# A change to a kernel

A Trainium2 kernel in Tile. Each change is traced through the code before it is run; then its result is given, and at the end why.

## The inputs

From the reference program:

~~~python
D_MODEL = 1024
BATCH = 1
SEQ = 256
DEPTH = 1
CTX_LEN = 256
GRID_W = 64
F_GROUPS = 4
F_GROUP_DIM = 128
F_DIM = F_GROUPS * F_GROUP_DIM
NQK_HEADS = 4
NV_HEADS = 8
DK = 128
DV = 128
QK_DIM = NQK_HEADS * DK
V_DIM = NV_HEADS * DV
QKV_DIM = 2 * QK_DIM + V_DIM
CONV_K = 3
CHUNK = 64
BETA_OFF = QKV_DIM
A_OFF = BETA_OFF + 2 * NV_HEADS
GDN_IN_COLS = A_OFF + 2 * NV_HEADS
Z_OFF = GDN_IN_COLS
F_OFF = Z_OFF + V_DIM
GA_OFF = F_OFF + F_DIM
GB_OFF = GA_OFF + D_MODEL
IN_COLS = GB_OFF + D_MODEL
N_EXPERTS = 32
TOP_K = 4
D_EXPERT = D_MODEL
SWIGLU_ALPHA = 1.702
SWIGLU_LIMIT = 7.0
MOE_BLOCK = 128
EPS = 1e-6
kernel_name = 'hybrid_fnet_gdn_moe_dit_block'
_drawn_inputs = setup_inputs
def setup_inputs(seed: int = 0) -> dict:
    key = jax.random.key(seed)
    ks = jax.random.split(key, 32)
    D = D_MODEL
    nrm = lambda k, shape, s: jax.random.normal(k, shape, jnp.float32) * s
    dt = jnp.exp(jax.random.uniform(ks[11], (DEPTH, 2, NV_HEADS), jnp.float32, math.log(1e-3), math.log(1e-1)))
    return {
        'x': nrm(ks[0], (BATCH, SEQ, D), 1.0),
        'c': nrm(ks[1], (BATCH, D), 1.0),
        'ctx': nrm(ks[2], (BATCH, CTX_LEN, D), 1.0),
        'c_ctx': nrm(ks[3], (D,), 1.0),
        'w_mod': nrm(ks[4], (DEPTH, D, 6 * D), 0.5 * D ** -0.5),
        'b_mod': nrm(ks[5], (DEPTH, 6 * D), 0.02),
        'norm1_g': 1.0 + nrm(ks[6], (DEPTH, D), 0.05),
        'norm2_g': 1.0 + nrm(ks[7], (DEPTH, D), 0.05),
        'w_in': nrm(ks[8], (DEPTH, D, IN_COLS), D ** -0.5),
        'conv_w': nrm(ks[9], (DEPTH, CONV_K, CONV_K, QKV_DIM), 1.0 / CONV_K),
        'a_log': jnp.log(jax.random.uniform(ks[10], (DEPTH, 2, NV_HEADS), jnp.float32, 1.0, 16.0)),
        'dt_bias': dt + jnp.log(-jnp.expm1(-dt)),
        'gdn_norm_g': 1.0 + nrm(ks[12], (DEPTH, DV), 0.05),
        'w_fourier_out': nrm(ks[13], (DEPTH, F_DIM, D), F_DIM ** -0.5),
        'w_gdn_out': nrm(ks[14], (DEPTH, V_DIM, D), V_DIM ** -0.5),
        'w_merge_out': nrm(ks[15], (DEPTH, D, D), D ** -0.5),
        'w_router': nrm(ks[16], (DEPTH, D, N_EXPERTS), D ** -0.5),
        'b_router': nrm(ks[17], (DEPTH, N_EXPERTS), 0.01),
        'w_gate': nrm(ks[18], (DEPTH, N_EXPERTS, D, D_EXPERT), D ** -0.5),
        'b_gate': nrm(ks[19], (DEPTH, N_EXPERTS, D_EXPERT), 0.01),
        'w_up': nrm(ks[20], (DEPTH, N_EXPERTS, D, D_EXPERT), D ** -0.5),
        'b_up': nrm(ks[21], (DEPTH, N_EXPERTS, D_EXPERT), 0.01),
        'w_down': nrm(ks[22], (DEPTH, N_EXPERTS, D_EXPERT, D), D_EXPERT ** -0.5),
        'b_down': nrm(ks[23], (DEPTH, N_EXPERTS, D), 0.01),
        'final_norm_g': 1.0 + nrm(ks[24], (D,), 0.05),
    }
def setup_inputs(seed=0):
    import zlib
    import numpy as np
    out = dict(_drawn_inputs(seed))
    spreads = {}
    factors = {'ctx': 4.506,
     'c_ctx': 5.917,
     'norm1_g': 3.125,
     'gdn_norm_g': 6.589,
     'b_router': 40.194,
     'b_gate': 64.0,
     'b_up': 64.0,
     'b_down': 64.0,
     'norm2_g': 6.104}
    for name, (base, spread) in spreads.items():
        noise = np.random.default_rng([zlib.crc32(name.encode()), seed]).standard_normal(out[name].shape)
        drawn = base * np.exp(spread * noise) if base else spread * noise
        out[name] = __import__('jax').numpy.asarray(drawn.astype(out[name].dtype))
    for name, factor in factors.items():
        out[name] = (out[name] * factor).astype(out[name].dtype)
    return out
~~~

## The kernel

This version passes the check below. Parts that the changes do not touch are left out, as marked.

~~~python
from contextlib import ExitStack
import numpy as np
import concourse.bass as bass
import concourse.tile as tile
from concourse import mybir
from concourse._compat import with_exitstack
F32 = mybir.dt.float32
U32 = mybir.dt.uint32
AF = mybir.ActivationFunctionType
ALU = mybir.AluOpType
AX = mybir.AxisListType
PSUM = bass.MemoryType.PSUM
D = 1024
EPS = 1e-6
DK = 128
NE = 32
CAP = 64
NPG = 16
KOFF, QOFF, VOFF, BOFF, ZOFF, FOFF, GAOFF, GBOFF = 512, 0, 1024, 2048, 2080, 3104, 3616, 4640
_C = {}
_o = 0
for _n, _w in (("ident", 128), ("mle", 128), ("mge", 128), ("mgt", 128), ("mlt", 128), ("par0", 128), ("par1", 128),
               ("cgt", 64), ("clt", 64), ("cle", 64), ("cge", 64), ("sel", 32), ("before", 128), ("ones", 128),
               ("iota", 64), ("cl", 1024), ("cc", 128), ("sc", 128)):
    _C[_n] = (_o, _w)
    _o += _w
NCST = _o
NEARLY = _C["cl"][0]
def _constants():
    a = np.zeros((128, NCST), np.float32)
    def put(n, v):
        o, w = _C[n]
        a[:, o:o + w] = v
    t = np.arange(128)[:, None]
    i = np.arange(128)[None, :]
    same = (t // 64) == (i // 64)
    put("ident", t == i)
    put("mle", same & (t <= i))
    put("mge", same & (t >= i))
    put("mgt", same & (t > i))
    put("mlt", same & (t < i))
    put("par0", np.broadcast_to(t < 64, (128, 128)))
    put("par1", np.broadcast_to(t >= 64, (128, 128)))
    j = np.arange(64)[None, :]
    tl = t % 64
    put("cgt", tl > j)
    put("clt", tl < j)
    put("cle", tl <= j)
    put("cge", tl >= j)
    put("sel", (t % 32) == np.arange(32)[None, :])
    put("before", t < i)
    put("ones", 1.0)
    put("iota", np.broadcast_to(j, (128, 64)))
    pos = np.arange(256)
    ang = 2.0 * np.pi * ((pos[:, None] * pos[None, :]) % 256) / 256.0
    cs = np.concatenate([np.cos(ang), np.sin(ang)], axis=1) / 16.0
    put("cl", cs.reshape(2, 128, 512).transpose(1, 0, 2).reshape(128, 1024))
    ang = 2.0 * np.pi * ((t * i) % 128) / 128.0
    put("cc", np.cos(ang) / np.sqrt(128.0))
    put("sc", -np.sin(ang) / np.sqrt(128.0))
    return a
@with_exitstack
def hybrid_block(es: ExitStack, tc: tile.TileContext, cst, x, c, ctx, c_ctx, w_mod, b_mod, norm1_g, norm2_g, w_in,
                 conv_w, a_log, dt_bias, gdn_norm_g, w_fourier_out, w_gdn_out, w_merge_out, w_router, b_router,
                 w_gate, b_gate, w_up, b_up, w_down, b_down, final_norm_g, out, dbg=None, upto=99):
    nc = tc.nc
    V, A, G, PE, SP = nc.vector, nc.scalar, nc.gpsimd, nc.tensor, nc.sync
    mm = PE.matmul
    cp = es.enter_context(tc.tile_pool(name="cp", bufs=1))
    pg = es.enter_context(tc.tile_pool(name="pg", bufs=NPG))
    t1 = es.enter_context(ExitStack())
    tmp = t1.enter_context(tc.tile_pool(name="tmp", bufs=2))
    ps = t1.enter_context(tc.tile_pool(name="ps", bufs=1, space=PSUM))
    _nb = {"pj": 2, "tp": 2, "sc": 4}
    def P(tag):
        return ps.tile([128, 512], F32, name="ps_" + tag, tag=tag, bufs=_nb[tag])
    def T(tag, bufs=2, n=512):
        return tmp.tile([128, n], F32, name=tag, tag=tag, bufs=bufs)
    def page(name):
        return pg.tile([128, 2048], F32, name=name, tag="pg")
    def load(src, name, eng=None):
        t_ = page(name)
        n = src.shape[1]
        (eng or SP).dma_start(out=t_.rearrange("p (a b) -> p a b", a=n), in_=src)
        return t_.rearrange("p (a b) -> p a b", a=n)
    def kview(w):
        return w.rearrange("(k p) n -> p k n", p=128)
    x0_pg = load(x[0].rearrange("(t p) d -> p t d", p=128), "x0_pg")
    ctx_pg = load(ctx[0].rearrange("(t p) d -> p t d", p=128), "ctx_pg")
    rows_a = T("vT", 2)[:, 0:128]
    rows_b = T("vT", 2)[0:56, 0:128]
    cw_rows = conv_w[0].rearrange("a b (j p) -> (a b j) p", p=128)
    A.dma_start(out=rows_b[16:24, :], in_=c[0].rearrange("(k p) -> k p", p=128))
    A.dma_start(out=rows_b[24:32, :], in_=c_ctx.rearrange("(k p) -> k p", p=128))
    A.dma_start(out=rows_b[32:40, :], in_=norm1_g[0].rearrange("(k p) -> k p", p=128))
    A.dma_start(out=rows_b[40:56, :], in_=b_mod[0, 0:2048].rearrange("(k p) -> k p", p=128))
    A.dma_start(out=rows_b[0:16, :], in_=cw_rows[128:144])
    cs = cp.tile([128, NEARLY], F32, name="cs")
    A.dma_start(out=cs, in_=cst[:, 0:NEARLY])
    A.dma_start(out=rows_a, in_=cw_rows[0:128])
    wm = [load(w_mod[0, k * 128:(k + 1) * 128, 0:2048].rearrange("p (a n) -> p a n", a=4), "wm") for k in range(8)]
    def C(n):
        o, w = _C[n]
        return cs[:, o:o + w]
    ident = C("ident")
    alog_b = cp.tile([128, 16], F32, name="alog_b")
    dtb_b = cp.tile([128, 16], F32, name="dtb_b")
    gng_b = cp.tile([128, 128], F32, name="gng_b")
    A.dma_start(out=alog_b, in_=a_log.rearrange("l d h -> l (d h)").broadcast_to([128, 16]))
    A.dma_start(out=dtb_b, in_=dt_bias.rearrange("l d h -> l (d h)").broadcast_to([128, 16]))
    A.dma_start(out=gng_b, in_=gdn_norm_g.broadcast_to([128, 128]))
    wba = cp.tile([128, 8, 32], F32, name="wba")
    A.dma_start(out=wba, in_=kview(w_in[0])[:, :, BOFF:BOFF + 32])
    wr = cp.tile([128, 8, 32], F32, name="wr")
    A.dma_start(out=wr, in_=kview(w_router[0]))
    def win(off, name):
        return [load(kview(w_in[0])[:, 4 * i:4 * i + 4, off:off + 512], name) for i in range(2)]
    colv = cp.tile([128, 184], F32, name="colv")
    p = P("tp")
    PE.transpose(p[:, 128:184], rows_b, ident[:56, :56])
    PE.transpose(p[:, 0:128], rows_a, ident)
    V.tensor_copy(colv, p[:, 0:184])
    def cw(tap, j):
        o = tap * 16 + j
        return colv[:, o:o + 1]
    scT = cp.tile([128, 8, 32], F32, name="scT")
    V.memset(scT, 0.0)
    A.activation(scT[:, :, 0:2], colv[:, 144:160].rearrange("p (s k) -> p k s", s=2), AF.Silu)
    pm = P("sc")
    for k in range(8):
        for j in range(4):
            mm(pm[32 * j:32 * j + 32, :], scT[:, k, :], wm[k][:, j, :], start=(k == 0), stop=(k == 7))
    mrow = T("mg", 3)
    A.copy(mrow, pm)
    pt = P("tp")
    for q in range(4):
        PE.transpose(pt[:, q * 128:(q + 1) * 128], mrow[:, q * 128:(q + 1) * 128], ident)
    sh1 = cp.tile([128, 8, 2], F32, name="sh1")
    a1 = cp.tile([128, 8, 2], F32, name="a1")
    ptv = pt.rearrange("p (cc w jj m) -> p w jj cc m", cc=4, w=2, jj=2)
    for w, dst in ((0, sh1), (1, a1)):
        V.tensor_tensor(out=dst.rearrange("p (jj cc) s -> p jj cc s", jj=2), in0=ptv[:, w, :, :, 0:2],
                        in1=colv[:, 168 + 8 * w:176 + 8 * w].rearrange("p (jj cc s) -> p jj cc s", jj=2, s=1).broadcast_to([128, 2, 4, 2]),
                        op=ALU.add)
    V.scalar_tensor_tensor(out=a1, in0=a1, scalar=1.0, in1=colv[:, 160:168].rearrange("p (k s) -> p k s", s=1).broadcast_to([128, 8, 2]),
                           op0=ALU.add, op1=ALU.mult)
    mh = cp.tile([128, 16], F32, name="mh")
    V.memset(mh, -0.5)
    ss = cp.tile([128, 4], F32, name="ss")
# ... lines 150 to 154 left out
    rstd = cp.tile([128, 4], F32, name="rstd")
    V.tensor_scalar(ss, ss, 1.0 / D, EPS, op0=ALU.mult, op1=ALU.add)
    G.tensor_tensor(out=rstd, in0=ss, in1=mh[:, 0:4], op=ALU.pow)
    xn = [page("xnc").rearrange("p (t d) -> p t d", t=2), page("xnx").rearrange("p (t d) -> p t d", t=2)]
# ... lines 159 to 161 left out
    uT = [page("uT0").rearrange("p (k t) -> p k t", k=4), page("uT1").rearrange("p (k t) -> p k t", k=4)]
    def u(k):
        return uT[k // 4][:, k % 4, :]
    for k in range(8):
        p = P("tp")
        for s in range(2):
            for t in range(2):
                PE.transpose(p[:, (2 * s + t) * 128:(2 * s + t + 1) * 128], xn[s][:, t, k * 128:(k + 1) * 128], ident)
        for s in range(2):
            m = 1 - s
            if k % 2 == 0:
                A.activation(u(k)[:, 256 * s:256 * s + 256], p[:, 256 * s:256 * s + 256], AF.Identity,
                             bias=sh1[:, k, m:m + 1], scale=a1[:, k, m:m + 1])
            else:
                V.tensor_scalar(u(k)[:, 256 * s:256 * s + 256], p[:, 256 * s:256 * s + 256], a1[:, k, m:m + 1],
                                sh1[:, k, m:m + 1], op0=ALU.mult, op1=ALU.add)
    if dbg:
        dbg("uT0", uT[0]); dbg("uT1", uT[1])
    if upto <= 1:
        return
    p = P("sc")
    for k in range(8):
        j = k % 4
        mm(p[32 * j:32 * j + 32, :], wba[:, k, :], u(k), start=(k < 4), stop=(k >= 4))
    bap = T("mg", 3)
    A.copy(bap, p)
    p = P("sc")
    for t in range(4):
        mm(p[:, t * 32:(t + 1) * 32], bap[:, t * 128:(t + 1) * 128], C("sel"), start=True, stop=True)
    ba = cp.tile([128, 4, 32], F32, name="ba")
    V.tensor_copy(ba, p[:, 0:128].rearrange("p (t n) -> p t n", t=4))
    def sm(name, *shape):
        return cp.tile([128, *shape], F32, name=name)
# ... lines 195 to 199 left out
    zz = sm("zz", 4, 16)
    V.tensor_tensor(out=zz, in0=ba[:, :, 16:32], in1=dtb_b.rearrange("p (o n) -> p o n", o=1).broadcast_to([128, 4, 16]), op=ALU.add)
    e1 = sm("e1", 4, 16)
    A.activation(e1, zz, AF.Abs)
    A.activation(e1, e1, AF.Exp, scale=-1.0)
# ... lines 205 to 207 left out
    A.activation(lnw, w1, AF.Ln)
    V.scalar_tensor_tensor(out=e1, in0=w1, scalar=-1.0, in1=e1, op0=ALU.add, op1=ALU.subtract)
    V.reciprocal(w1, w1)
    V.tensor_mul(e1, e1, w1)
    V.tensor_sub(lnw, lnw, e1)
    V.scalar_tensor_tensor(out=zz, in0=zz, scalar=0.0, in1=lnw, op0=ALU.max, op1=ALU.add)
    nea = sm("nea", 16)
    A.activation(nea, alog_b, AF.Exp)
    lg = sm("lg", 4, 16)
    V.scalar_tensor_tensor(out=lg, in0=zz, scalar=-1.0, in1=nea.rearrange("p (o n) -> p o n", o=1).broadcast_to([128, 4, 16]),
                           op0=ALU.mult, op1=ALU.mult)
    p = P("sc")
    for d in range(2):
        r = lg[:, :, 8 * d:8 * d + 8]
        mm(p[:, 32 * d:32 * d + 32], C("mle" if d == 0 else "mge"), r, start=True, stop=True)
        mm(p[:, 64 + 32 * d:96 + 32 * d], C("mgt" if d == 0 else "mlt"), r, start=True, stop=True)
        mm(p[:, 128 + 64 * d:192 + 64 * d], C("par0" if d == 0 else "par1"), lg, start=True, stop=True)
    ex = sm("ex", 256)
    A.activation(ex, p[:, 0:256], AF.Exp)
    egc = ex[:, 0:64].rearrange("p (d t h) -> p d t h", d=2, t=4)
    erest = ex[:, 64:128].rearrange("p (d t h) -> p d t h", d=2, t=4)
    ege = ex[:, 128:256].rearrange("p (q t n) -> p q t n", q=2, t=4)
    def conv(raw, has_ctx, j, dst):
        w_ = 512 if has_ctx else 256
        o = 256 if has_ctx else 0
        acc = T("acc", 3)
        A.activation(acc[:, :w_], raw[:, :w_], AF.Copy, scale=cw(4, j))
        def tap(ov, iv, wap):
            V.scalar_tensor_tensor(out=ov, in0=iv, scalar=wap, in1=ov, op0=ALU.mult, op1=ALU.add)
        if has_ctx:
            tap(acc[:, 1:256], raw[:, 0:255], cw(3, j))
# ... lines 239 to 241 left out
        for dr in (-1, 0, 1):
            for dc in (-1, 0, 1):
                if dr == 0 and dc == 0:
                    continue
                r0, r1 = max(0, -dr), min(4, 4 - dr)
# ... lines 247 to 251 left out
    for h in range(4):
        p = P("pj")
        for k in range(8):
            mm(p, wk[k // 4][:, k % 4, h * 128:(h + 1) * 128], u(k), start=(k == 0), stop=(k == 7))
        conv(p, True, 4 + h, kT[:, h, :])
    ktok = page("ktok").rearrange("p (t n) -> p t n", t=4)
    ssk = sm("ssk", 16)
    for t in range(4):
        p = P("tp")
        for h in range(4):
            PE.transpose(p[:, h * 128:(h + 1) * 128], kT[:, h, t * 128:(t + 1) * 128], ident)
        A.copy(ktok[:, t, :], p)
        sq = T("bv", 2, 1024)[:, 0:512]
        G.tensor_tensor(out=sq, in0=ktok[:, t, :], in1=ktok[:, t, :], op=ALU.mult)
        V.tensor_reduce(out=ssk[:, 4 * t:4 * t + 4], in_=sq.rearrange("p (h n) -> p h n", h=4), axis=AX.X, op=ALU.add)
# ... lines 267 to 274 left out
        V.tensor_tensor(out=bn[:, d].rearrange("p t (h o) -> p t h o", o=2),
                        in0=beta[:, :, 8 * d:8 * d + 8].rearrange("p t (h o) -> p t h o", o=2), in1=nkb, op=ALU.mult)
        V.tensor_tensor(out=bn2[:, d].rearrange("p t (h o) -> p t h o", o=2),
                        in0=bn[:, d].rearrange("p t (h o) -> p t h o", o=2), in1=nkb, op=ALU.mult)
    V.scalar_tensor_tensor(out=cf, in0=bn2, scalar=-1.0, in1=egc, op0=ALU.mult, op1=ALU.mult)
# ... lines 280 to 288 left out
    if dbg:
        dbg("kT", kT); dbg("lg", lg); dbg("beta", beta); dbg("nk", nk); dbg("ex", ex); dbg("mix", mix)
    def bc3(ap, a, b):
        return ap.rearrange("p (o n) -> p o n", o=1).broadcast_to([128, a, b])
    kkm = page("kkm").rearrange("p (d m n) -> p d m n", d=2, n=64)
    for t2 in range(2):
# ... lines 295 to 301 left out
        for d in range(2):
            V.tensor_tensor(out=kkm[:, d, 8 * t2:8 * t2 + 8, :], in0=p.rearrange("p (m n) -> p m n", n=64),
                            in1=bc3(C("cgt" if d == 0 else "clt"), 8, 64), op=ALU.mult)
    def decay(t, d, lhs, col):
        r = T("rr", 2)
        G.tensor_tensor(out=r.rearrange("p (h n) -> p h n", h=8),
                        in0=lg[:, t, 8 * d:8 * d + 8].rearrange("p (h o) -> p h o", o=1).broadcast_to([128, 8, 64]),
                        in1=bc3(C(col), 8, 64), op=ALU.mult)
        e = P("sc")
        mm(e, C(lhs), r, start=True, stop=True)
        dd = T("ye", 2)
        A.activation(dd, e, AF.Exp)
        return dd.rearrange("p (g o n) -> p g o n", g=4, o=2)
# ... lines 315 to 353 left out
        V.tensor_tensor(out=qm.rearrange("p (m n) -> p m n", n=64), in0=p.rearrange("p (m n) -> p m n", n=64),
                        in1=bc3(C("cle" if d == 0 else "cge"), 8, 64), op=ALU.mult)
# ... lines 356 to 451 left out
    A.dma_start(out=dft, in_=cst[:, NEARLY:NCST])
# ... lines 453 to 471 left out
    S = None
    for s in range(2):
        for n in range(4):
# ... lines 475 to 478 left out
            R = [slice(64 * hf[d], 64 * hf[d] + 64) for d in range(2)]
# ... lines 480 to 484 left out
            Sn = None if last else tmp.tile([128, 2, 1024], F32, name="S", tag="S", bufs=2)
            for g in range(2):
# ... lines 487 to 512 left out
                if not last:
                    for d in range(2):
# ... lines 515 to 519 left out
                        if first:
                            A.copy(Sn[:, d, 512 * g:512 * g + 512], p)
                        else:
                            for hl in range(4):
                                h = 4 * g + hl
                                V.scalar_tensor_tensor(out=Sn[:, d, h * 128:h * 128 + 128], in0=S[:, d, h * 128:h * 128 + 128],
                                                       scalar=ege[:, hf[d], ti[d], 8 * d + h:8 * d + h + 1], in1=p[:, hl * 128:hl * 128 + 128],
                                                       op0=ALU.mult, op1=ALU.add)
                if s == 1:
                    p = P("sc")
                    for hl in range(4):
                        h = 4 * g + hl
                        for d in range(2):
                            mm(p[R[d], hl * 128:hl * 128 + 128], qk[R[d], d, ch[d] // 2, h, :], ysb[R[d], hl * 128:hl * 128 + 128], start=True, stop=True)
                    isb = T("isb", 2)
                    A.copy(isb, p)
                    p = P("sc")
                    for kl in range(2):
                        kh = 2 * g + kl
                        for d in range(2):
                            o = (ti[d] - 2) * 128 + 64 * hf[d]
                            mm(p[R[d], 256 * kl:256 * kl + 256], qT[:, kh, o:o + 64], S[:, d, kh * 256:kh * 256 + 256], start=True, stop=True)
                    for hl in range(4):
                        h = 4 * g + hl
                        V.scalar_tensor_tensor(out=o_st[n // 2][:, n % 2, h * 128:h * 128 + 128], in0=p[:, hl * 128:hl * 128 + 128],
                                               scalar=mix[:, 3, st, h:h + 1], in1=isb[:, hl * 128:hl * 128 + 128], op0=ALU.mult, op1=ALU.add)
            S = Sn
            if dbg and st == 3:
                dbg("S4", S)
    if upto <= 5:
        return
    gab = [page("gab0").rearrange("p (j t) -> p j t", j=4), page("gab1").rearrange("p (j t) -> p j t", j=4)]
    for g in range(2):
        wga = win(GAOFF + 512 * g, "wga")
        wgb = win(GBOFF + 512 * g, "wgb")
        for j in range(4):
            p = P("pj")
            for b, w in enumerate((wga, wgb)):
                for k in range(8):
                    mm(p[:, 256 * b:256 * b + 256], w[k // 4][:, k % 4, j * 128:(j + 1) * 128], u(k)[:, 256:512], start=(k == 0), stop=(k == 7))
            A.activation(gab[g][:, j, :], p, AF.Sigmoid)
    mrow2 = []
    for b in range(2):
# ... lines 563 to 566 left out
        A.dma_start(out=br[0:128:32, :], in_=b_mod[0, o:o + 2048].rearrange("(j n) -> j n", j=4))
# ... lines 568 to 571 left out
        mr = T("isb", 2)
        V.tensor_tensor(out=mr, in0=pm, in1=br, op=ALU.add)
        mrow2.append(mr)
    mod_a = page("mod_a").rearrange("p (a n) -> p a n", a=2)
# ... lines 576 to 580 left out
    n2b = T("bv", 2, 1024)
    A.dma_start(out=n2b, in_=norm2_g.broadcast_to([128, 1024]))
    V.scalar_tensor_tensor(out=a2b, in0=a2b, scalar=1.0, in1=n2b, op0=ALU.add, op1=ALU.mult)
    if dbg:
        dbg("mod_a", mod_a); dbg("mod_b", mod_b)
    oo = page("oo").rearrange("p (t v) -> p t v", t=2)
    ms = sm("ms", 2, 8)
    for t in range(2):
        for hh in range(2):
            r = slice(64 * hh, 64 * hh + 64)
            nf, nb = 2 * t + hh, 3 - 2 * t - hh
            V.tensor_tensor(out=oo[r, t, :], in0=o_st[nf // 2][r, nf % 2, :], in1=o_st[nb // 2][r, nb % 2, :], op=ALU.add)
        for h in range(8):
            junk = T("bv", 2, 1024)
            A.activation(junk[:, 0:128], oo[:, t, h * 128:(h + 1) * 128], AF.Square, accum_out=ms[:, t, h:h + 1])
    V.scalar_tensor_tensor(out=ms.rearrange("p t (h o) -> p (t h) o", o=2), in0=ms.rearrange("p t (h o) -> p (t h) o", o=2), scalar=1.0 / DK,
                           in1=epsn.rearrange("p t (h o) -> p (t h) o", o=1).broadcast_to([128, 8, 2]), op0=ALU.mult, op1=ALU.add)
    G.tensor_tensor(out=ms.rearrange("p t h -> p (t h)"), in0=ms.rearrange("p t h -> p (t h)"), in1=mh, op=ALU.pow)
    if dbg:
        dbg("oo", oo)
    ybT = page("ybT").rearrange("p (k t) -> p k t", k=8)
    for t in range(2):
# ... lines 603 to 605 left out
        for hq in range(2):
            p = P("tp")
            for hl in range(4):
                h = 4 * hq + hl
                PE.transpose(p[:, hl * 128:(hl + 1) * 128], oo[:, t, h * 128:(h + 1) * 128], ident)
            A.copy(ybT[:, 4 * hq:4 * hq + 4, t * 128:(t + 1) * 128], p.rearrange("p (k n) -> p k n", k=4))
    wfo = [load(kview(w_fourier_out[0])[:, 2 * i:2 * i + 2, :], "wfo") for i in range(2)]
    wgo = [load(kview(w_gdn_out[0])[:, 2 * i:2 * i + 2, :], "wgo") for i in range(4)]
    mT = page("mT").rearrange("p (k t) -> p k t", k=8)
    for j in range(8):
# ... lines 616 to 621 left out
        V.tensor_tensor(out=mg, in0=p, in1=gab[j // 4][:, j % 4, :], op=ALU.mult)
        G.tensor_tensor(out=mT[:, j, :], in0=mg[:, 0:256], in1=mg[:, 256:512], op=ALU.add)
    wmo = [load(kview(w_merge_out[0])[:, 2 * i:2 * i + 2, :], "wmo") for i in range(4)]
    x_pg = load(x[0].rearrange("(t p) d -> p t d", p=128), "x_pg")
    ss2 = sm("ss2", 2)
    for t in range(2):
        for g in range(2):
# ... lines 629 to 632 left out
            V.tensor_tensor(out=mg, in0=p, in1=g1b[:, 512 * g:512 * g + 512], op=ALU.mult)
            V.tensor_tensor(out=x_pg[:, t, 512 * g:512 * g + 512], in0=x_pg[:, t, 512 * g:512 * g + 512], in1=mg, op=ALU.add)
    if dbg:
        dbg("x1", x_pg)
    h2 = page("h2").rearrange("p (t d) -> p t d", t=2)
    for t in range(2):
        junk = T("bv", 2, 1024)
        A.activation(junk, x_pg[:, t, :], AF.Square, accum_out=ss2[:, t:t + 1])
        V.tensor_scalar(ss2[:, t:t + 1], ss2[:, t:t + 1], 1.0 / D, EPS, op0=ALU.mult, op1=ALU.add)
        G.tensor_tensor(out=ss2[:, t:t + 1], in0=ss2[:, t:t + 1], in1=mh[:, 0:1], op=ALU.pow)
        V.scalar_tensor_tensor(out=h2[:, t, :], in0=x_pg[:, t, :], scalar=ss2[:, t:t + 1], in1=a2b, op0=ALU.mult, op1=ALU.mult)
        V.tensor_tensor(out=h2[:, t, :], in0=h2[:, t, :], in1=sh2b, op=ALU.add)
    h2T = page("h2T").rearrange("p (k t) -> p k t", k=8)
    for t in range(2):
        for kq in range(2):
            p = P("tp")
            for kl in range(4):
                PE.transpose(p[:, kl * 128:(kl + 1) * 128], h2[:, t, (4 * kq + kl) * 128:(4 * kq + kl + 1) * 128], ident)
            A.copy(h2T[:, 4 * kq:4 * kq + 4, t * 128:(t + 1) * 128], p.rearrange("p (k n) -> p k n", k=4))
    p = P("sc")
    for k in range(8):
        j = k % 4
        mm(p[32 * j:32 * j + 32, 0:256], wr[:, k, :], h2T[:, k, :], start=(k < 4), stop=(k >= 4))
    lp = T("mg", 3)
    A.copy(lp[:, 0:256], p[:, 0:256])
    p = P("sc")
    for t in range(2):
        mm(p[:, t * 32:(t + 1) * 32], lp[:, t * 128:(t + 1) * 128], C("sel"), start=True, stop=True)
    brb = sm("brb", 32)
    A.dma_start(out=brb, in_=b_router.broadcast_to([128, 32]))
    lo = sm("lo", 2, 32)
    V.tensor_tensor(out=lo, in0=p[:, 0:64].rearrange("p (t n) -> p t n", t=2), in1=bc3(brb, 2, 32), op=ALU.add)
    m8 = sm("m8", 2, 8)
    ix = cp.tile([128, 2, 8], U32, name="ix")
    ixf = sm("ixf", 2, 8)
    et = sm("et", 2, 4)
    sw = sm("sw", 2)
    msk = sm("msk", 2, 32)
    wt = sm("wt", 2, 32)
    nmx = sm("nmx", 2)
    hot = sm("hot", 4, 32)
    hw = sm("hw", 4, 32)
    iota = C("iota")
    for t in range(2):
        V.max(m8[:, t, :], lo[:, t, :])
        V.max_index(ix[:, t, :], m8[:, t, :], lo[:, t, :])
        V.tensor_copy(ixf[:, t, :], ix[:, t, :])
        V.tensor_scalar_mul(nmx[:, t:t + 1], m8[:, t, 0:1], -1.0)
        A.activation(et[:, t, :], m8[:, t, 0:4], AF.Exp, bias=nmx[:, t:t + 1], accum_out=sw[:, t:t + 1])
        V.reciprocal(sw[:, t:t + 1], sw[:, t:t + 1])
        V.tensor_scalar_mul(et[:, t, :], et[:, t, :], sw[:, t:t + 1])
        V.tensor_tensor(out=hot, in0=bc3(iota[:, 0:32], 4, 32), in1=ixf[:, t, 0:4].rearrange("p (h o) -> p h o", o=1).broadcast_to([128, 4, 32]),
                        op=ALU.is_equal)
        V.tensor_tensor(out=hw, in0=hot, in1=et[:, t, :].rearrange("p (h o) -> p h o", o=1).broadcast_to([128, 4, 32]), op=ALU.mult)
        V.tensor_reduce(out=msk[:, t, :], in_=hot.rearrange("p q e -> p e q"), axis=AX.X, op=ALU.add)
        V.tensor_reduce(out=wt[:, t, :], in_=hw.rearrange("p q e -> p e q"), axis=AX.X, op=ALU.add)
    p = P("sc")
    mm(p[:, 0:32], C("before"), msk[:, 0, :], start=True, stop=True)
    mm(p[:, 32:64], C("before"), msk[:, 1, :], start=True, stop=False)
    mm(p[:, 32:64], C("ones"), msk[:, 0, :], start=False, stop=True)
    posm = sm("posm", 2, 32)
    V.scalar_tensor_tensor(out=posm, in0=p[:, 0:64].rearrange("p (t n) -> p t n", t=2), scalar=1.0, in1=msk, op0=ALU.add, op1=ALU.mult)
    V.tensor_scalar_add(posm, posm, -1.0)
    if dbg:
        dbg("h2", h2); dbg("lo", lo); dbg("wt", wt); dbg("posm", posm)
    if upto <= 6:
        return
    t1.close()
    tmp = es.enter_context(tc.tile_pool(name="tmp2", bufs=2, reuse_waits="tile"))
    ps2 = es.enter_context(tc.tile_pool(name="ps2", bufs=1, space=PSUM, reuse_waits="tile"))
    _nb2 = {"gu": 3, "dn": 1, "tp": 2, "st": 2}
    def Q(tag):
        return ps2.tile([128, 512], F32, name="ps_" + tag, tag=tag, bufs=_nb2[tag])
    bias = tmp.tile([96, 1024], F32, name="bias", bufs=1)
    A.dma_start(out=bias[0:32, :], in_=b_gate[0])
    A.dma_start(out=bias[32:64, :], in_=b_up[0])
    A.dma_start(out=bias[64:96, :], in_=b_down[0])
    fng = tmp.tile([128, 1024], F32, name="fng", bufs=1)
    A.dma_start(out=fng, in_=final_norm_g.rearrange("(o n) -> o n", o=1).broadcast_to([128, 1024]))
    acc = page("acc").rearrange("p (t d) -> p t d", t=2)
    wpad = T("oh", 2)
    V.memset(wpad, 0.0)
    wpv = wpad.rearrange("p (t n) -> p t n", n=128)
    for t in range(2):
        V.tensor_copy(wpv[:, t, 64:96], wt[:, t, :])
    p = Q("tp")
    for t in range(2):
        PE.transpose(p[:, t * 128:(t + 1) * 128], wpv[:, t, :], ident)
    wT0 = T("ow", 2)
    A.copy(wT0[:, 0:256], p[:, 0:256])
    for t in range(2):
        for g in range(2):
            p = Q("st")
            mm(p, wT0[64:96, t * 128:(t + 1) * 128], bias[64:96, 512 * g:512 * g + 512], start=True, stop=True)
            V.tensor_copy(acc[:, t, 512 * g:512 * g + 512], p)
    def prep(j):
        oh = T("oh", 2)
        ohv = oh[:, 0:256].rearrange("p (t e n) -> p t e n", t=2, e=2)
        V.tensor_tensor(out=ohv, in0=iota.rearrange("p (a b n) -> p a b n", a=1, b=1).broadcast_to([128, 2, 2, 64]),
                        in1=posm[:, :, 2 * j:2 * j + 2].rearrange("p t (e o) -> p t e o", o=1).broadcast_to([128, 2, 2, 64]), op=ALU.is_equal)
        ow = T("ow", 2)
        owv = ow[:, 0:512].rearrange("p (t e b n) -> p t e b n", t=2, e=2, b=2)
        for b in range(2):
            G.tensor_tensor(out=owv[:, :, :, b, :], in0=ohv,
                            in1=wt[:, :, 2 * j:2 * j + 2].rearrange("p t (e o) -> p t e o", o=1).broadcast_to([128, 2, 2, 64]), op=ALU.mult)
        xg = T("xg", 2, 1024).rearrange("p (k n) -> p k n", k=8)
        for kq in range(2):
            p = Q("tp")
            for kl in range(4):
                k = 4 * kq + kl
                for t in range(2):
                    mm(p[:, kl * 128:(kl + 1) * 128], h2[:, t, k * 128:(k + 1) * 128], oh[:, 128 * t:128 * t + 128], start=(t == 0), stop=(t == 1))
            A.copy(xg[:, 4 * kq:4 * kq + 4, :], p.rearrange("p (k n) -> p k n", k=4))
        wT = T("wT", 2).rearrange("p (e n) -> p e n", e=2)
        p = Q("tp")
        for e in range(2):
            for t in range(2):
                PE.transpose(p[:, (2 * e + t) * 128:(2 * e + t + 1) * 128], ow[:, 256 * t + 128 * e:256 * t + 128 * e + 128], ident)
        A.copy(wT, p.rearrange("p (e n) -> p e n", e=2))
        return xg, wT
    def wload(w, e, name):
        return [load(kview(w[0, e])[:, 2 * i:2 * i + 2, :], name) for i in range(4)]
    def gate_up(e, xg):
        el = e % 2
        wg = wload(w_gate, e, "wg")
        wu = wload(w_up, e, "wu")
        pp = []
        for b, w in enumerate((wg, wu)):
            p = Q("gu")
            oneh = ident[32 * b:32 * b + 32, 32 * b + e:32 * b + e + 1].broadcast_to([32, 64])
            for g in range(2):
                mm(p[64 * g:64 * g + 64, :], oneh, bias[32 * b:32 * b + 32, 512 * g:512 * g + 512], start=True, stop=False)
            for k in range(8):
                for g in range(2):
                    mm(p[64 * g:64 * g + 64, :], xg[:, k, 64 * el:64 * el + 64], w[k // 2][:, k % 2, 512 * g:512 * g + 512],
                       start=False, stop=(k == 7))
            pp.append(p)
        gt = T("gt", 2)
        V.tensor_scalar_min(gt, pp[0], 7.0)
        sg = T("sg", 2)
        A.activation(sg, gt, AF.Sigmoid, scale=1.702)
        up = T("up", 2)
        V.tensor_scalar(up, pp[1], 7.0, -7.0, op0=ALU.min, op1=ALU.max)
        V.scalar_tensor_tensor(out=up, in0=up, scalar=1.0, in1=gt, op0=ALU.add, op1=ALU.mult)
        G.tensor_tensor(out=up, in0=up, in1=sg, op=ALU.mult)
        p = Q("tp")
        for q in range(4):
            PE.transpose(p[:, q * 128:(q + 1) * 128], up[:, q * 128:(q + 1) * 128], ident)
        aT = T("aT", 2).rearrange("p (q n) -> p q n", q=4)
        A.copy(aT, p.rearrange("p (q n) -> p q n", q=4))
        return aT
    def down(e, aT, wT):
        wd = wload(w_down, e, "wd")
        p = Q("dn")
        for f in range(8):
            for g in range(2):
                mm(p[64 * g:64 * g + 64, :], aT[:, f % 4, 64 * (f // 4):64 * (f // 4) + 64], wd[f // 2][:, f % 2, 512 * g:512 * g + 512],
                   start=(f == 0), stop=(f == 7))
        ys = T("ys", 2)
        A.copy(ys, p)
        for g in range(2):
            for t in range(2):
                p = Q("st")
                mm(p, wT[64 * g:64 * g + 64, e % 2, t * 128:(t + 1) * 128], ys[64 * g:64 * g + 64, :], start=True, stop=True)
                V.tensor_tensor(out=acc[:, t, 512 * g:512 * g + 512], in0=acc[:, t, 512 * g:512 * g + 512], in1=p, op=ALU.add)
    cur = prep(0)
    for e in range(NE):
        if e % 2 == 0 and e > 0:
            cur = nxt
        aT = gate_up(e, cur[0])
        if e % 2 == 1 and e + 1 < NE:
            nxt = prep((e + 1) // 2)
        down(e, aT, cur[1])
    ssf = sm("ssf", 2)
    for t in range(2):
        V.tensor_tensor(out=acc[:, t, :], in0=acc[:, t, :], in1=g2b, op=ALU.mult)
        V.tensor_tensor(out=acc[:, t, :], in0=acc[:, t, :], in1=x_pg[:, t, :], op=ALU.add)
        junk = T("xg", 2, 1024)
        A.activation(junk, acc[:, t, :], AF.Square, accum_out=ssf[:, t:t + 1])
        V.tensor_scalar(ssf[:, t:t + 1], ssf[:, t:t + 1], 1.0 / D, EPS, op0=ALU.mult, op1=ALU.add)
        G.tensor_tensor(out=ssf[:, t:t + 1], in0=ssf[:, t:t + 1], in1=mh[:, 0:1], op=ALU.pow)
        V.scalar_tensor_tensor(out=acc[:, t, :], in0=acc[:, t, :], scalar=ssf[:, t:t + 1], in1=fng, op0=ALU.mult, op1=ALU.mult)
        SP.dma_start(out=out[0, t * 128:(t + 1) * 128, :], in_=acc[:, t, :])
_INS = ['x', 'c', 'ctx', 'c_ctx', 'w_mod', 'b_mod', 'norm1_g', 'norm2_g', 'w_in', 'conv_w', 'a_log', 'dt_bias', 'gdn_norm_g',
        'w_fourier_out', 'w_gdn_out', 'w_merge_out', 'w_router', 'b_router', 'w_gate', 'b_gate', 'w_up', 'b_up', 'w_down', 'b_down',
        'final_norm_g']
_OUTS = [((1, 256, 1024), 'float32')]
def kernel(**inputs):
    import numpy as _np
    import concourse.bacc as _bacc
    import concourse.tile as _tile
    from concourse import mybir as _mybir
    from concourse.bass_utils import run_bass_kernel_spmd as _run
    nc = _bacc.Bacc("TRN2", target_bir_lowering=False, num_devices=1)
    arrays, args = {}, []
    for name in ['cst'] + _INS:
        a = _np.ascontiguousarray(_constants() if name == 'cst' else inputs[name])
        arrays[f"in_{name}_dram"] = a
        args.append(nc.dram_tensor(f"in_{name}_dram", a.shape, _mybir.dt.from_np(a.dtype), kind="ExternalInput").ap())
    for i, (shape, dtype) in enumerate(_OUTS):
        dt = _mybir.dt.from_np(_np.dtype(dtype))
        args.append(nc.dram_tensor(f"out_{i}_dram", shape, dt, kind="ExternalOutput").ap())
    with _tile.TileContext(nc) as tc:
        hybrid_block(tc, *args)
    r = _run(nc, [arrays], core_ids=[0])
    got = tuple(r.results[0][f"out_{i}_dram"] for i in range(len(_OUTS)))
    return got[0]
~~~

## The check

Each version is built for the chip and then run in the instruction-level simulator with its race detector on. The run must end, and the outputs must be finite and agree with the reference within bounds. A version can fail by a data race, a semaphore race, a deadlock, NaN or inf, wrong values, a read of memory that it has not written, or a refusal by the build. The simulator fills memory that was never written with NaN and refuses most reads of bytes that still belong to an earlier tile. Tile gives a tile its slot at its first write; tiles of one tag take their slots in the order in which the code first writes them, while other ready work may be reordered; a deadlock over slots is found when the kernel is built. The race detector takes semaphore waits and drains, with what follows from them, as order. Queue order serves between TensorE's matmuls and transposes, except in the row-tile case below; on another engine it does not order a compute instruction's write after an earlier compute instruction's read, whatever the distance. It also counts as data races, when nothing orders them, two engines on one PSUM bank and 32-partition quadrant, reads included; two matmuls from different row tiles of one tiling mode into one bank and quadrant; and two Pool instructions in which different Q7 cores both read or both write the same 16 partitions, the cores being counted from each operand's start partition. A wait on an engine's compute instruction covers its earlier compute instructions. Most reads of SBUF or PSUM bytes last written under another tensor's name are refused, padding included.

## Change 1, to the kernel above

~~~diff
--- before.py
+++ after.py
@@ -6,6 +6,7 @@
 from concourse._compat import with_exitstack
 F32 = mybir.dt.float32
 U32 = mybir.dt.uint32
+I32 = mybir.dt.int32
 AF = mybir.ActivationFunctionType
 ALU = mybir.AluOpType
 AX = mybir.AxisListType
@@ -15,13 +16,15 @@
 DK = 128
 NE = 32
 CAP = 64
+NOV = 15
+OVAT = 15
 NPG = 16
 KOFF, QOFF, VOFF, BOFF, ZOFF, FOFF, GAOFF, GBOFF = 512, 0, 1024, 2048, 2080, 3104, 3616, 4640
 _C = {}
 _o = 0
 for _n, _w in (("ident", 128), ("mle", 128), ("mge", 128), ("mgt", 128), ("mlt", 128), ("par0", 128), ("par1", 128),
                ("cgt", 64), ("clt", 64), ("cle", 64), ("cge", 64), ("sel", 32), ("before", 128), ("ones", 128),
-               ("iota", 64), ("cl", 1024), ("cc", 128), ("sc", 128)):
+               ("iota", 64), ("pid", 1), ("cl", 1024), ("cc", 128), ("sc", 128)):
     _C[_n] = (_o, _w)
     _o += _w
 NCST = _o
@@ -51,6 +54,7 @@
     put("before", t < i)
     put("ones", 1.0)
     put("iota", np.broadcast_to(j, (128, 64)))
+    put("pid", t % 32)
     pos = np.arange(256)
     ang = 2.0 * np.pi * ((pos[:, None] * pos[None, :]) % 256) / 256.0
     cs = np.concatenate([np.cos(ang), np.sin(ang)], axis=1) / 16.0
@@ -725,47 +729,81 @@
             p = Q("st")
             mm(p, wT0[64:96, t * 128:(t + 1) * 128], bias[64:96, 512 * g:512 * g + 512], start=True, stop=True)
             V.tensor_copy(acc[:, t, 512 * g:512 * g + 512], p)
-    def prep(j):
+    p = Q("tp")
+    mm(p[0:32, 0:128], msk[:, 0, :], C("ones"), start=True, stop=False)
+    mm(p[0:32, 0:128], msk[:, 1, :], C("ones"), start=False, stop=True)
+    nvT = T("oh", 2)[0:32, 0:128]
+    V.tensor_single_scalar(nvT, p[0:32, 0:128], CAP + 0.5, ALU.is_gt)
+    for b in range(2, 256 // CAP):
+        V.scalar_tensor_tensor(out=nvT, in0=p[0:32, 0:128], scalar=CAP * b + 0.5, in1=nvT, op0=ALU.is_gt, op1=ALU.add)
+    p = Q("tp")
+    mm(p[:, 0:32], nvT, C("before")[0:32, 0:32], start=True, stop=True)
+    mm(p[:, 32:64], nvT, ident[0:32, 0:32], start=True, stop=True)
+    mm(p[:, 64:65], nvT, C("ones")[0:32, 0:1], start=True, stop=True)
+    nv = sm("nv", 65)
+    V.tensor_copy(nv, p[:, 0:65])
+    nov_i = cp.tile([128, 1], I32, name="nov_i")
+    V.tensor_copy(nov_i, nv[:, 64:65])
+    sel = T("gt", 2)[:, 0:NOV * 32].rearrange("p (i e) -> p i e", e=32)
+    sb_ = T("sg", 2)[:, 0:NOV * 32].rearrange("p (i e) -> p i e", e=32)
+    it_b = iota[:, 0:NOV].rearrange("p (i o) -> p i o", o=1).broadcast_to([128, NOV, 32])
+    V.tensor_tensor(out=sb_, in0=it_b, in1=bc3(nv[:, 0:32], NOV, 32), op=ALU.subtract)
+    V.tensor_tensor(out=sel, in0=sb_, in1=bc3(nv[:, 32:64], NOV, 32), op=ALU.is_lt)
+    V.scalar_tensor_tensor(out=sel, in0=sb_, scalar=0.0, in1=sel, op0=ALU.is_ge, op1=ALU.mult)
+    ov_b, ov_e = sm("ov_b", NOV), sm("ov_e", NOV)
+    V.scalar_tensor_tensor(out=sb_, in0=sb_, scalar=1.0, in1=sel, op0=ALU.add, op1=ALU.mult)
+    V.tensor_reduce(out=ov_b, in_=sb_, axis=AX.X, op=ALU.add)
+    V.tensor_tensor(out=sb_, in0=sel, in1=bc3(iota[:, 0:32], NOV, 32), op=ALU.mult)
+    V.tensor_reduce(out=ov_e, in_=sb_, axis=AX.X, op=ALU.add)
+    ov_ei = cp.tile([128, NOV], I32, name="ov_ei")
+    V.tensor_copy(ov_ei, ov_e)
+    ov_h, ov_p, ov_w = sm("ov_h", NOV), sm("ov_p", NOV, 2), sm("ov_w", NOV, 2)
+    V.tensor_scalar(ov_h, ov_e, C("pid"), None, op0=ALU.is_equal)
+    for t in range(2):
+        V.tensor_tensor(out=sb_, in0=sel, in1=bc3(posm[:, t, :], NOV, 32), op=ALU.mult)
+        V.tensor_reduce(out=ov_p[:, :, t], in_=sb_, axis=AX.X, op=ALU.add)
+        V.scalar_tensor_tensor(out=ov_p[:, :, t], in0=ov_b, scalar=-float(CAP), in1=ov_p[:, :, t], op0=ALU.mult, op1=ALU.add)
+        V.tensor_tensor(out=sb_, in0=sel, in1=bc3(wt[:, t, :], NOV, 32), op=ALU.mult)
+        V.tensor_reduce(out=ov_w[:, :, t], in_=sb_, axis=AX.X, op=ALU.add)
+    def prep(pos, wgt, ne, x=""):
+        n = 64 * ne
         oh = T("oh", 2)
-        ohv = oh[:, 0:256].rearrange("p (t e n) -> p t e n", t=2, e=2)
-        V.tensor_tensor(out=ohv, in0=iota.rearrange("p (a b n) -> p a b n", a=1, b=1).broadcast_to([128, 2, 2, 64]),
-                        in1=posm[:, :, 2 * j:2 * j + 2].rearrange("p t (e o) -> p t e o", o=1).broadcast_to([128, 2, 2, 64]), op=ALU.is_equal)
+        ohv = oh[:, 0:2 * n].rearrange("p (t e n) -> p t e n", t=2, e=ne)
+        V.tensor_tensor(out=ohv, in0=iota.rearrange("p (a b n) -> p a b n", a=1, b=1).broadcast_to([128, 2, ne, 64]),
+                        in1=pos.rearrange("p t (e o) -> p t e o", o=1).broadcast_to([128, 2, ne, 64]), op=ALU.is_equal)
         ow = T("ow", 2)
-        owv = ow[:, 0:512].rearrange("p (t e b n) -> p t e b n", t=2, e=2, b=2)
+        owv = ow[:, 0:4 * n].rearrange("p (t e b n) -> p t e b n", t=2, e=ne, b=2)
         for b in range(2):
             G.tensor_tensor(out=owv[:, :, :, b, :], in0=ohv,
-                            in1=wt[:, :, 2 * j:2 * j + 2].rearrange("p t (e o) -> p t e o", o=1).broadcast_to([128, 2, 2, 64]), op=ALU.mult)
-        xg = T("xg", 2, 1024).rearrange("p (k n) -> p k n", k=8)
+                            in1=wgt.rearrange("p t (e o) -> p t e o", o=1).broadcast_to([128, 2, ne, 64]), op=ALU.mult)
+        xg = T("xg" + x, 1 if x else 2, 512 * ne).rearrange("p (k n) -> p k n", k=8)
         for kq in range(2):
             p = Q("tp")
             for kl in range(4):
                 k = 4 * kq + kl
                 for t in range(2):
-                    mm(p[:, kl * 128:(kl + 1) * 128], h2[:, t, k * 128:(k + 1) * 128], oh[:, 128 * t:128 * t + 128], start=(t == 0), stop=(t == 1))
-            A.copy(xg[:, 4 * kq:4 * kq + 4, :], p.rearrange("p (k n) -> p k n", k=4))
-        wT = T("wT", 2).rearrange("p (e n) -> p e n", e=2)
+                    mm(p[:, kl * n:(kl + 1) * n], h2[:, t, k * 128:(k + 1) * 128], oh[:, n * t:n * t + n], start=(t == 0), stop=(t == 1))
+            A.copy(xg[:, 4 * kq:4 * kq + 4, :], p[:, 0:4 * n].rearrange("p (k n) -> p k n", k=4))
+        wT = T("wT" + x, 1 if x else 2, 256 * ne).rearrange("p (e n) -> p e n", e=ne)
         p = Q("tp")
-        for e in range(2):
+        for e in range(ne):
             for t in range(2):
-                PE.transpose(p[:, (2 * e + t) * 128:(2 * e + t + 1) * 128], ow[:, 256 * t + 128 * e:256 * t + 128 * e + 128], ident)
-        A.copy(wT, p.rearrange("p (e n) -> p e n", e=2))
+                PE.transpose(p[:, (2 * e + t) * 128:(2 * e + t + 1) * 128], ow[:, 2 * n * t + 128 * e:2 * n * t + 128 * e + 128], ident)
+        A.copy(wT, p[:, 0:256 * ne].rearrange("p (e n) -> p e n", e=ne))
         return xg, wT
     def wload(w, e, name):
         return [load(kview(w[0, e])[:, 2 * i:2 * i + 2, :], name) for i in range(4)]
-    def gate_up(e, xg):
-        el = e % 2
-        wg = wload(w_gate, e, "wg")
-        wu = wload(w_up, e, "wu")
+    def gate_up(wgu, xg, oneh):
         pp = []
-        for b, w in enumerate((wg, wu)):
+        for b in range(2):
             p = Q("gu")
-            oneh = ident[32 * b:32 * b + 32, 32 * b + e:32 * b + e + 1].broadcast_to([32, 64])
+            r = slice(32 * b, 32 * b + 32)
             for g in range(2):
-                mm(p[64 * g:64 * g + 64, :], oneh, bias[32 * b:32 * b + 32, 512 * g:512 * g + 512], start=True, stop=False)
+                mm(p[64 * g:64 * g + 64, :], oneh[b], bias[r, 512 * g:512 * g + 512], start=True, stop=False)
             for k in range(8):
+                w = wgu(b, k)
                 for g in range(2):
-                    mm(p[64 * g:64 * g + 64, :], xg[:, k, 64 * el:64 * el + 64], w[k // 2][:, k % 2, 512 * g:512 * g + 512],
-                       start=False, stop=(k == 7))
+                    mm(p[64 * g:64 * g + 64, :], xg[:, k, :], w[:, 512 * g:512 * g + 512], start=False, stop=(k == 7))
             pp.append(p)
         gt = T("gt", 2)
         V.tensor_scalar_min(gt, pp[0], 7.0)
@@ -781,28 +819,52 @@
         aT = T("aT", 2).rearrange("p (q n) -> p q n", q=4)
         A.copy(aT, p.rearrange("p (q n) -> p q n", q=4))
         return aT
-    def down(e, aT, wT):
-        wd = wload(w_down, e, "wd")
+    def down(wd, aT, wT):
         p = Q("dn")
         for f in range(8):
+            w = wd(f)
             for g in range(2):
-                mm(p[64 * g:64 * g + 64, :], aT[:, f % 4, 64 * (f // 4):64 * (f // 4) + 64], wd[f // 2][:, f % 2, 512 * g:512 * g + 512],
+                mm(p[64 * g:64 * g + 64, :], aT[:, f % 4, 64 * (f // 4):64 * (f // 4) + 64], w[:, 512 * g:512 * g + 512],
                    start=(f == 0), stop=(f == 7))
         ys = T("ys", 2)
         A.copy(ys, p)
         for g in range(2):
             for t in range(2):
                 p = Q("st")
-                mm(p, wT[64 * g:64 * g + 64, e % 2, t * 128:(t + 1) * 128], ys[64 * g:64 * g + 64, :], start=True, stop=True)
+                mm(p, wT[64 * g:64 * g + 64, t * 128:(t + 1) * 128], ys[64 * g:64 * g + 64, :], start=True, stop=True)
                 V.tensor_tensor(out=acc[:, t, 512 * g:512 * g + 512], in0=acc[:, t, 512 * g:512 * g + 512], in1=p, op=ALU.add)
-    cur = prep(0)
+    def further_blocks():
+        n_ov = nc.values_load(nov_i[0:1, 0:1], min_val=0, max_val=NOV)
+        with tc.For_i(0, n_ov) as i:
+            e = nc.values_load(ov_ei[0:1, bass.ds(i, 1)], engines=[mybir.EngineType.SP], min_val=0, max_val=NE - 1)
+            cur_ = T("cur", 1, 5)
+            V.tensor_copy(cur_[:, 0:2], ov_p[:, bass.ds(i, 1), :].rearrange("p o t -> p (o t)"))
+            V.tensor_copy(cur_[:, 2:4], ov_w[:, bass.ds(i, 1), :].rearrange("p o t -> p (o t)"))
+            V.tensor_copy(cur_[:, 4:5], ov_h[:, bass.ds(i, 1)])
+            def wchunk(w, k):
+                t_ = T("ovw", 1, 1024)
+                SP.dma_start(out=t_, in_=w[0, bass.ds(e, 1), k * 128:(k + 1) * 128, :].rearrange("o p n -> p (o n)"))
+                return t_
+            xg, wT = prep(cur_[:, 0:2].rearrange("p (t e) -> p t e", e=1), cur_[:, 2:4].rearrange("p (t e) -> p t e", e=1), 1, "ov")
+            oneh = [cur_[32 * b:32 * b + 32, 4:5].broadcast_to([32, 64]) for b in range(2)]
+            aT = gate_up(lambda b, k: wchunk((w_gate, w_up)[b], k), xg, oneh)
+            down(lambda f: wchunk(w_down, f), aT, wT[:, 0, :])
+    def pair(j):
+        return prep(posm[:, :, 2 * j:2 * j + 2], wt[:, :, 2 * j:2 * j + 2], 2)
+    nxt = pair(0)
     for e in range(NE):
-        if e % 2 == 0 and e > 0:
+        if e % 2 == 0:
             cur = nxt
-        aT = gate_up(e, cur[0])
-        if e % 2 == 1 and e + 1 < NE:
-            nxt = prep((e + 1) // 2)
-        down(e, aT, cur[1])
+        wgu = [wload(w_gate, e, "wg"), wload(w_up, e, "wu")]
+        wd = wload(w_down, e, "wd")
+        el = e % 2
+        oneh = [ident[32 * b:32 * b + 32, 32 * b + e:32 * b + e + 1].broadcast_to([32, 64]) for b in range(2)]
+        aT = gate_up(lambda b, k: wgu[b][k // 2][:, k % 2, :], cur[0][:, :, 64 * el:64 * el + 64], oneh)
+        if el == 1 and e + 1 < NE:
+            nxt = pair((e + 1) // 2)
+        down(lambda f: wd[f // 2][:, f % 2, :], aT, cur[1][:, el, :])
+        if e == OVAT:
+            further_blocks()
     ssf = sm("ssf", 2)
     for t in range(2):
         V.tensor_tensor(out=acc[:, t, :], in0=acc[:, t, :], in1=g2b, op=ALU.mult)
~~~

### Trace

1. Hunks in order.
 - `I32`, `NOV = 15`, `OVAT = 15`: constants.
 - `("pid", 1)` before `cl`: `cs` and `NEARLY` grow by one column; `put("pid", t % 32)`.
 - After the `acc` seeding: new `tp` banks, `oh`/`gt`/`sg` tiles, and cp tiles `nv, nov_i, ov_b, ov_e, ov_ei, ov_h, ov_p, ov_w`.
 - `prep(pos, wgt, ne, x)`: general width; tags `xg`/`wT` or `xgov`/`wTov`.
 - `gate_up`, `down`: weights come from callables, and slices are passed in.
 - `further_blocks`: runtime loop, tags `cur`, `ovw`, dynamic indices `i`, `e`.
 - Main loop: `wd` loads move ahead of `gate_up`; `further_blocks()` runs after e = 15.

2. Constants. `pid` is written from `t` of shape [128,1] into `a[:, o:o+1]`; shapes agree. Early columns were 7*128 + 4*64 + 32 + 128 + 128 + 64 = 1504 and are now 1505. `cs` is loaded from `cst[:, 0:NEARLY]`, so `C("pid")` is written before any use. `NCST - NEARLY` stays 1280 columns, so the `dft` load keeps its size. The lines that slice `dft` are left out; since `cl, cc, sc` move together, relative offsets do not change.

3. Is NOV = 15 large enough? 256 tokens times 4 gives 1024 assignments. A first extra block takes 65 assignments, two take 129, three take 193, and an expert holds at most 256. Fifteen single extras need 975, and a sixteenth would need 1040. Five triples use 965 and leave 59, no further block. Seven doubles use 903 and leave 121, one more, making 15. The bound is 15.

4. Counts. `mm(p[0:32, 0:128], msk[:, 0, :], C("ones"), start=True...)` and its partner with start=False form one group in a bank of its own: 32 rows holding each expert's count in all 128 columns. `nvT` becomes (c > 64.5), then adds (c > 128.5) and (c > 192.5), as `range(2, 4)` gives b = 2, 3. For c = 65 that is 1, for 193 it is 3. Each Vector instruction has one PSUM input and one SBUF tensor at most, all at partition 0, which suits the Trainium skill's PSUM page on one PSUM tensor input.

5. Prefix. `mm(p[:, 0:32], nvT, C("before")[0:32, 0:32])` gives the sum over e of nv[e] where e < j, the exclusive prefix, equal on all 128 partitions. Identity gives nv[j], and ones gives the total. Do three start=True groups in one bank hurt one another? Each is a single matmul on disjoint columns; the PSUM page says the first flag clears bits and not data, and nothing accumulates afterwards. All have K = 32 from partition 0, so one row tile. `nv` reads exactly 65 written columns.

6. Block selection. `sb_` = i - prefix; `sel` = (sb_ < nv) and (sb_ >= 0). With an expert at prefix 2 and nv 2: i = 2 gives 0, i = 3 gives 1, i = 4 fails the first test. `ov_b` sums (sb_+1)*sel, so 1 then 2. `ov_e` sums sel times iota, the expert index. All columns are written, 15*32 = 480 of 512. In-place elementwise outputs use the same pattern as their input. `ov_p` = posm - 64*b; an unrouted token has -1 - 64b and matches no iota value. A token at position 70 gives 6. In the main pass 70 matches nothing in 0..63, so it is not counted twice. For unused i all sums are zero, and they are not visited.

7. Integers: `nov_i` and `ov_ei` are conversions of small whole floats, exact. `ov_h` compares ov_e with the [P,1] fp32 `pid`: partition 32b + e is 1 on each group, which matches `bias` rows 0:32 (gate) and 32:64 (up).

8. `prep` with ne = 2: n = 128, `oh[:, n*t:n*t+n]` is 128t, `ow` index 256t + 128e, `xg` width 1024, `wT` 512; all equal the old numbers. With ne = 1: n = 64, oh uses 0:128; `xgov` is 512 = 8*64; PSUM columns 0:256 are written by kl = 0..3 and then read. `ow` is laid out (t, b, n) with t step 128, and the transpose reads 128t to 128t + 128. Every transposed element is written by the two `G.tensor_tensor` calls, b = 0, 1. `wTov` is 256 wide, read at t*128. The Pool instructions use partition 0 starts for all operands, so the same core serves the same 16 partitions.

9. `gate_up`/`down`. Main path: `xg` is `cur[0][:, :, 64*el:64*el+64]`, indexed `[:, k, :]`, as before; `cur[1][:, el, :]` likewise. In the loop `cur_[32*b:32*b+32, 4:5].broadcast_to([32, 64])` has the same form and start partitions as the ident slice: row tile 0 into one `gu` bank, row tile 32 into the other. Within one bank, the two g halves lie in different quadrants.

10. Loop slots. `ovw` has one buffer and 24 tiles per trip (16 gate/up, 8 down). Could chunk k+1 wait for itself? The code calls `w = wgu(b, k)`, then two matmuls, then the next chunk; the first-write order equals the code order, and chunk k's readers need only `xg`, already copied, and the bias. Closed. `gu` needs 2 of 3, `tp` 2, `dn` 1, `st` 2 in sequence; each is read before a later tile of its tag needs the slot. `xgov`, `wTov`, `cur` have one tile each per trip. The pair held across the loop (`nxt` = pair(8)) sits in `xg`/`wT`, which the loop does not touch. Between trips the default back edge is a full drain and barrier, so trip 2's `ovw` DMA cannot overtake trip 1's last matmul, and `acc` is carried safely. For a count of zero the body is skipped.

11. Pages. In the experts phase `acc, h2, x_pg, mod_a, mod_b` hold 5 of 16 visible slots; 11 remain if no other page stays live. `wload` now requests 12 before the first matmul. Is that a cycle? The twelfth, wd[3], waits for wg[0], whose readers need wg[0] and `xg` only, and neither depends on wd[3]. The SP load order wg, wu, wd is as before. No cycle.

12. Dynamic operands. `nov_i[0:1, 0:1]` and `ov_ei[0:1, ds(i,1)]` are written by Vector before the loop; Tile orders tracked reads. `e` is loaded on SP, where its DMA issues. `w[0, ds(e,1), 128k:128k+128, :]` gives [128, 1024], matching the `ovw` tile, within bounds for e up to 31. Vector's dynamic slices `ov_p[:, ds(i,1), :]` copy [128,2]. The exact acceptance of `values_load`, of `For_i` without a step and of `tensor_single_scalar` is a builder matter that the code does not contradict.

13. Space. tmp2 holds bias 4 + fng 4 + oh 4 + ow 4 + xg 8 + wT 4 + gt, sg, up, aT, ys 20 = 48 KiB, now plus 4096 + 2048 + 1024 + 32 B, about 55 KiB. Pages take 128 KiB. The visible cp tiles come to roughly 19 KiB including under 1 KiB of new ones. That is about 202 of 208 KiB. The earlier `tmp` pool is partly left out and grows only through cp, by under 1 KiB; its total cannot be formed.

14. Weighing. No access found lacks a writer, an order or a slot. The riskiest new access is the single-buffer `ovw` chunk under a runtime expert index; it is closed by `w = wgu(b, k)` sitting directly before its two readers, and by the full back-edge barrier. The remaining doubt is the builder's treatment of the runtime loop and values. The forecast is that the version should pass.

Verdict before the run: it passes the check (chance of passing: 76 in 100).

### Result

The version passed the check.

## Why change 1 passed

A near version deadlocked:

~~~text
DeadlockException: Deadlock detected!
Tile xg_5010 (needed by I-4979, BassTileLoopBlock from kernel.py::838) is waiting for a slot of tag 'xg' (without tag= or offset=, a tile's tag is its name) of pool 'tmp2' (bufs=2); only 1 of that tag's slots is held (by xg_4906), but this control-flow block can't start until as many are free as its body uses.
Tile wg_5278 (needed by I-5279, InstDMACopy from kernel.py::88) is waiting for a slot of tag 'pg' of pool 'pg' (bufs=16); all of that tag's slots are held by acc_2876, h2_2767, mod_b_2474, wd_5186, wd_5188, wd_5190, wd_5192, wg_5170, wg_5172, wg_5174, wg_5176, wu_5178, wu_5180, wu_5182, wu_5184, x_pg_2716.
[cut]
~~~

From that version to this one:

~~~diff
--- before.py
+++ after.py
@@ -766,5 +766,5 @@
         V.tensor_tensor(out=sb_, in0=sel, in1=bc3(wt[:, t, :], NOV, 32), op=ALU.mult)
         V.tensor_reduce(out=ov_w[:, :, t], in_=sb_, axis=AX.X, op=ALU.add)
-    def prep(pos, wgt, ne):
+    def prep(pos, wgt, ne, x=""):
         n = 64 * ne
         oh = T("oh", 2)
@@ -777,5 +777,5 @@
             G.tensor_tensor(out=owv[:, :, :, b, :], in0=ohv,
                             in1=wgt.rearrange("p t (e o) -> p t e o", o=1).broadcast_to([128, 2, ne, 64]), op=ALU.mult)
-        xg = T("xg", 2, 1024)[:, 0:8 * n].rearrange("p (k n) -> p k n", k=8)
+        xg = T("xg" + x, 1 if x else 2, 512 * ne).rearrange("p (k n) -> p k n", k=8)
         for kq in range(2):
             p = Q("tp")
@@ -785,5 +785,5 @@
                     mm(p[:, kl * n:(kl + 1) * n], h2[:, t, k * 128:(k + 1) * 128], oh[:, n * t:n * t + n], start=(t == 0), stop=(t == 1))
             A.copy(xg[:, 4 * kq:4 * kq + 4, :], p[:, 0:4 * n].rearrange("p (k n) -> p k n", k=4))
-        wT = T("wT", 2)[:, 0:256 * ne].rearrange("p (e n) -> p e n", e=ne)
+        wT = T("wT" + x, 1 if x else 2, 256 * ne).rearrange("p (e n) -> p e n", e=ne)
         p = Q("tp")
         for e in range(ne):
@@ -843,12 +843,10 @@
             V.tensor_copy(cur_[:, 4:5], ov_h[:, bass.ds(i, 1)])
             def wchunk(w, k):
-                t_ = T("xg", 2, 1024)
+                t_ = T("ovw", 1, 1024)
                 SP.dma_start(out=t_, in_=w[0, bass.ds(e, 1), k * 128:(k + 1) * 128, :].rearrange("o p n -> p (o n)"))
                 return t_
-            xg, wT = prep(cur_[:, 0:2].rearrange("p (t e) -> p t e", e=1), cur_[:, 2:4].rearrange("p (t e) -> p t e", e=1), 1)
+            xg, wT = prep(cur_[:, 0:2].rearrange("p (t e) -> p t e", e=1), cur_[:, 2:4].rearrange("p (t e) -> p t e", e=1), 1, "ov")
             oneh = [cur_[32 * b:32 * b + 32, 4:5].broadcast_to([32, 64]) for b in range(2)]
-            xs = T("wT", 2).rearrange("p (k n) -> p k n", k=8)
-            V.tensor_copy(xs, xg)
-            aT = gate_up(lambda b, k: wchunk((w_gate, w_up)[b], k), xs, oneh)
+            aT = gate_up(lambda b, k: wchunk((w_gate, w_up)[b], k), xg, oneh)
             down(lambda f: wchunk(w_down, f), aT, wT[:, 0, :])
     def pair(j):
~~~

The easiest place to break was slot supply at the runtime loop. The near version's message states the rule: a control-flow block "can't start until as many are free as its body uses". `further_blocks()` runs right after e = 15, when `nxt = pair((e + 1) // 2)` has already given pair 8 its `xg` and `wT` tiles, and these stay live until experts 16 and 17.

In the near version the body took `xg` slots both in `prep` and in `wchunk` (`t_ = T("xg", 2, 1024)`). The tag has two slots and one was held by `xg_4906`, likely the pair-8 tile, so the loop block could never start. Work after it stalled too: the second line shows a `wg` load finding all 16 `pg` slots held, twelve of them by expert weights, likely the next expert's.

`wT` had the same shape: `xs = T("wT", 2)` besides the one in `prep`. The part of the message shown does not name it.

In this version `T("xg" + x, 1 if x else 2, 512 * ne)`, the matching `wT` line and `T("ovw", 1, 1024)` give the body tags that only the loop uses, so nothing outside holds them. The other tags the body shares (`oh`, `ow`, `gt`, `sg`, `up`, `aT`, `ys` and the PSUM tags) hold no tile across the loop: each tile is last read in the set-up code, in its own `prep`, `gate_up` or `down`, or, for `aT`, in the `down` that follows.

On a chip. No chip run of this version is shown, and a pass in the simulator leaves that open.

The trace in hindsight. The forecast was right. Step 10 decided it: it notes that the pair held across the loop "sits in `xg`/`wT`, which the loop does not touch". It argued from per-tile order, though, and did not have the message's rule that the block needs all its slots free at once.

Step 11 is false in "The twelfth, wd[3], waits for wg[0]": its own five held pages plus twelve loads make 17, but the near message lists `acc`, `h2`, `mod_b`, `x_pg` and no `mod_a`, so four are held and twelve slots are free.

Step 13's 48 KiB recounts correctly: 4+4+4+4+8+4+20; its roughly 19 KiB for cp rests partly on left-out lines.

The pass settles the doubts of steps 12 and 14 over `values_load`, `For_i` without a step and `tensor_single_scalar`.

To carry over. When a runtime loop is added in Tile, check for each tag its body takes slots from how many slots tiles live across the loop hold, because the block starts only when the slots its body takes are free together.
